# A change to a kernel

A Trainium2 kernel in raw Bass. Each change is traced through the code before it is run; then its result is given, and at the end why.

## The inputs

From the reference program:

~~~python
D_MODEL = 1024
BATCH = 1
SEQ = 512
DEPTH = 1
MIX_WIDTH = D_MODEL // 2
DN_HEADS = 4
DN_DIM = MIX_WIDTH // DN_HEADS
DN_CONV = 5
CHUNK = 64
POOL_WINDOWS = (2, 4, 8, 16)
POOL_GROUPS = 4
POOL_DIM = MIX_WIDTH // POOL_GROUPS
ML_HEADS = 4
ML_V_DIM = MIX_WIDTH // ML_HEADS
ML_QK_DIM = ML_V_DIM // 2
N_BRANCH = 3
N_EXPERTS = 32
N_GROUPS = 8
EXPERTS_PER_GROUP = N_EXPERTS // N_GROUPS
TOP_K = 2
D_EXPERT = D_MODEL // 2
MOE_BLOCK = 128
LN_EPS = 1e-5
NORM_EPS = 1e-6
SPLITS = (3 * MIX_WIDTH,
          MIX_WIDTH,
          2 * DN_HEADS,
          2 * DN_HEADS,
          MIX_WIDTH,
          ML_HEADS * ML_QK_DIM,
          ML_HEADS * ML_QK_DIM,
          MIX_WIDTH,
          MIX_WIDTH,
          2 * ML_HEADS,
          2 * ML_HEADS,
          N_BRANCH * D_MODEL)
D_IN_PROJ = sum(SPLITS)
kernel_name = 'hybrid_gdn_pool_mlstm_grouped_moe_encoder'
~~~

The reference program's inputs, by name, type and shape:

~~~text
x: float32 [1, 512, 1024]
ln_in_g: float32 [1024]
ln_in_b: float32 [1024]
w_in: float32 [1, 1024, 7200]
dn_conv_w: float32 [1, 5, 1536]
dn_a_log: float32 [1, 8]
dn_dt_bias: float32 [1, 8]
dn_norm_w: float32 [1, 512]
pool_w: float32 [1, 4, 128, 128]
pool_scale: float32 [1, 512]
ml_gate_b: float32 [1, 16]
ml_norm_w: float32 [1, 512]
w_branch: float32 [1, 3, 512, 1024]
w_out: float32 [1, 1024, 1024]
ln_mix_g: float32 [1, 1024]
ln_mix_b: float32 [1, 1024]
router_w: float32 [1024, 32]
router_b: float32 [32]
moe_w1: float32 [1, 32, 1024, 512]
moe_w3: float32 [1, 32, 1024, 512]
moe_w2: float32 [1, 32, 512, 1024]
ln_ffn_g: float32 [1, 1024]
ln_ffn_b: float32 [1, 1024]
~~~

## The kernel

This version passes the check below. Parts that the changes do not touch are left out, as marked.

~~~python
import concourse.bass as bass
from concourse import mybir
from concourse.alu_op_type import AluOpType as ALU
from contextlib import ExitStack
import numpy as np
F32 = mybir.dt.float32
F32R = mybir.dt.float32r
I32 = mybir.dt.int32
ACT = mybir.ActivationFunctionType
AX = mybir.AxisListType
P = 128
SEQ, DM = 512, 1024
NT = SEQ // P
KT = DM // P
MW = DM // 2
NH = 4
DV = MW // NH
# ... lines 18 to 27 left out
NRAW, NSPLIT = 12, 3
# ... lines 29 to 33 left out
C_Q, C_K, C_V, C_Z, C_A, C_U, C_MQ, C_MV, C_MO, C_I, C_G = (
    0, MW, 2 * MW, int(OFF[1]), int(OFF[2]), int(OFF[4]), int(OFF[5]), int(OFF[7]), int(OFF[8]), int(OFF[9]), int(OFF[11]))
BASE = 8
LEVELS = [8, 16, 32, 64]
NL = len(LEVELS)
def constants():
    i = np.arange(P)[None, :]
    j = np.arange(P)[:, None]
    upto, after = (j <= i), (j >= i)
# ... lines 43 to 48 left out
    row = np.stack([np.concatenate([token, 2 * token + k], axis=2) for k in range(2)], axis=1)
# ... lines 50 to 61 left out
        half = win // 2
# ... lines 63 to 73 left out
PRODUCTS = ((0, 0), (0, 1), (1, 0))
class Chain:
    def __init__(self, eng, sem):
        self.eng, self.sem, self.n, self.base = eng, sem, 0, 0
    def add(self, ins):
        self.n += 1
        ins.then_inc(self.sem, 1)
        return ins
    def wait(self):
        self.eng.wait_ge(self.sem, self.base + self.n)
    def link(self, ins):
        self.add(ins)
        self.wait()
# ... lines 87 to 91 left out
SM_CONV, SM_NORM, SM_W, SM_BIAS, SM_RB, SM_RW = 0, 60, 72, 328, 360, 392
SM_COLS = 392 + KT * NE
def hybrid_encoder(nc, x, ln_in_g, ln_in_b, w_in, pool_w, w_branch, w_out, ln_mix_g, ln_mix_b,
                   moe_w1, moe_w3, moe_w2, ln_ffn_g, ln_ffn_b, const, small, out):
    root = ExitStack()
    stages = [[]]
    def sem(name):
        stages[-1].append(nc.alloc_semaphore(name))
        return stages[-1][-1]
# ... lines 101 to 118 left out
    with root:
        def sb(stack, name, shape, dt=F32, side=None):
            return stack.enter_context(nc.sbuf_tensor(name, shape, dt, side=side))
        def pb(stack, name, shape=(P, 512), dt=F32):
            return stack.enter_context(nc.psum_tensor(name, list(shape), dt))
        cst = sb(root, "cst", [P, COFF["upto"][0] + 2 * DM + TE_COLS])
        sml = sb(root, "sml", [P, SM_COLS])
        epsc = sb(root, "epsc", [P, 4])
# ... lines 127 to 130 left out
        h2 = sb(root, "h2", [P, NT, DM])
        mixer = ExitStack()
        yT = sb(mixer, "yT", [P, 3, NH, SEQ])
        inputs = ExitStack()
        h_part = [sb(inputs, f"h_part{i}", [P, KT, SEQ], F32R) for i in range(2)]
# ... lines 136 to 152 left out
        w_rows = w_in.rearrange("(p k) n -> p k n", k=KT)
# ... lines 154 to 158 left out
        deltanet(nc, sem, sb, pb, cn, locals())
        next_stage()
        attention.close()
# ... lines 162 to 196 stand in the diff
    mk = v["mk"]
    kTok, vTok, beta, cum, gg, mq, mvx, mrow, acol, emx = (
        v[k] for k in ("kTok", "vTok", "beta", "cum", "gg", "mq", "mvx", "mrow", "acol", "emx"))
    ident, ones = v["ident"], v["ones"]
    st = ExitStack()
    with st:
        h = v["h2"]
        raw_rooms = [r[:, :, :, :].rearrange("p t h e -> p (t h e)").rearrange("p (k n) -> p k n", k=KT) for r in (kTok, vTok)]
        raw_rooms += [h[:, 2 * i:2 * i + 2, :].rearrange("p a b -> p (a b)").rearrange("p (k n) -> p k n", k=KT) for i in range(2)]
        wsplit = sb(st, "wsplit", [P, 2, 2, KT, 256], F32R)
        w_part = [[wsplit[:, r, i, :, :] for i in range(2)] for r in range(2)]
# ... lines 208 to 215 stand in the diff
        sp = sb(st, "sp", [P, 3, NT, 16])
        ab = sb(st, "ab", [P, NT, 32])
        others = sb(st, "others", [P, NT, 8])
# ... lines 219 to 221 left out
        vT = yT[:, 0, :, :]
        sq, nrm = sb(st, "sq", [P, 2, SEQ]), sb(st, "nrm", [P, 2, SEQ])
        tp = [pb(st, f"tp{i}") for i in range(2)]
        pj = [pb(st, f"pj{i}") for i in range(3)]
        gps = pb(st, "gps")
        rps = [pb(st, f"rps{i}") for i in range(2)]
        ident_in, const_in, small_in, ln_in = sem("ident_in"), sem("const_in"), sem("small_in"), sem("ln_in")
        x_in = [sem(f"x_in{t}") for t in range(NT)]
        rows_proj, rows_copied = sem("gate_rows_proj"), sem("gate_rows_copied")
        pw_in, h_out = sem("pw_in"), sem("h_out")
        chunk_in = [sem(f"chunk_in{i}") for i in range(2)]
# ... lines 233 to 240 stand in the diff
        conv_done, silu_done = sem("conv_done"), sem("silu_done")
        gate_abs = sem("gate_abs")
        gate_exp, gate_in, gate_ln, gates_done = sem("gate_exp"), sem("gate_in"), sem("gate_ln"), sem("gates_done")
# ... lines 244 to 251 left out
        W = 256
        starts = [at + W * i for at in (C_Q, C_K, C_V, C_MQ, C_MV, C_U, C_MO, C_Z) for i in range(2)]
# ... lines 254 to 259 stand in the diff
            else:
                eng.wait_ge(w_low_dve, c + 1 if c < POOL_LOW[0] else c + 1 - len(POOL_LOW))
        def raw_room(c):
            return raw_rooms[c if c < 2 else 2 + c % 2]
        w_rows = w_in.rearrange("(p k) n -> p k n", k=KT)
        NQKV = 12
        with nc.Block() as block:
            @block.sync
# ... lines 268 to 284 stand in the diff
                    if c >= 4:
                        wait_low(sp_, c - 2)
                    sp_.dma_start(raw_room(c), w_rows[:, :, at:at + W]).then_inc(chunk_in[c % 2], 16)
# ... lines 288 to 302 stand in the diff
                    wait_low(pe, c)
                    for m in range(2):
                        if n >= 3:
                            pe.wait_ge(proj_copied, n - 2)
                        if C_MV <= starts[c] < C_MV + MW:
                            for half in range(2):
                                t = 2 * m + half
                                for k in range(KT):
                                    for a, b in PRODUCTS:
                                        last = pe.matmul(pj[n % 3][:, W * half:W * half + W], h_part[a][:, k, t * P:(t + 1) * P],
                                                         w_part[c % 2][b][:, k, :], start=(k == 0 and a + b == 0),
                                                         stop=(k == KT - 1 and a == 1))
                        else:
                            for k in range(KT):
                                for a, b in PRODUCTS:
                                    last = pe.matmul(pj[n % 3][:, :], w_part[c % 2][a][:, k, m * P:(m + 1) * P], h_part[b][:, k, :],
                                                     start=(k == 0 and a + b == 0), stop=(k == KT - 1 and a == 1))
                        last.then_inc(proj_done, 1)
                        n += 1
                        if between is not None:
                            between(2 * (c % 2) + m)
# ... lines 324 to 330 stand in the diff
                        last = pe.matmul(rps[0][0:32, :], ws_part[a][:, k, :], h_part[b][:, k, :],
                                         start=(k == 0 and a + b == 0), stop=(k == KT - 1 and a == 1))
                last.then_inc(rows_proj, 1)
                def gate_rows(m):
                    if m == 1:
                        pe.wait_ge(rows_copied, 1)
                        for t in range(NT):
                            last = pe.transpose(gps[:, t * 32:(t + 1) * 32], nrm[0:32, 0, t * P:(t + 1) * P], ident[0:32, 0:32])
                        last.then_inc(small_proj, 1)
                chunk_pair(1, gate_rows)
# ... lines 341 to 357 left out
                def head_sum(m):
# ... lines 359 to 361 left out
                    pe.matmul(tp[m % 2][:, :], ones, sq[:, m % 2, :], start=True, stop=True).then_inc(sum_done, 1)
                def token_rows(m):
# ... lines 364 to 370 left out
                    for hd in range(NH):
                        src = qkT[:, 1, hd, :] if m < 4 else vT[:, hd, :]
                        last = pe.transpose(tp[m % 2][:, hd * P:(hd + 1) * P], src[:, t * P:(t + 1) * P], ident)
                    last.then_inc(tok_turned, 1)
                def pool_mix(g):
# ... lines 376 to 378 left out
                    pe.matmul(rps[g % 2][:, :], pw[:, g, :], yT[:, 1, g, :], start=True, stop=True).then_inc(pool_mixed, 1)
# ... lines 380 to 386 left out
                chunk_pair(5, lambda m: head_sum(4 + m))
# ... lines 388 to 390 left out
                chunk_pair(6, both_rows)
                pe.wait_ge(pw_in, 16)
                chunk_pair(7, pool_mix)
# ... lines 394 to 404 stand in the diff
                    act.wait_ge(chunk_in[c % 2], 16 * (c // 2 + 1))
# ... lines 406 to 418 stand in the diff
                def token_gates():
                    act.wait_ge(small_proj, 1)
                    act.activation(ab[:, :, :], gps[:, 0:128].rearrange("p (t n) -> p t n", t=NT), ACT.Copy).then_inc(small_copied, 1)
# ... lines 422 to 426 left out
                    act.activation(sp[:, 1, :, :], sp[:, 1, :, :], ACT.Exp, scale=-1.0).then_inc(gate_exp, 1)
                    act.activation(sml[:, SM_BIAS:SM_BIAS + 8], sml[:, SM_BIAS:SM_BIAS + 8], ACT.Exp).then_inc(gate_exp, 1)
                    act.wait_ge(gate_exp, 1)
                    act.activation(sp[:, 1, :, :], sp[:, 1, :, :], ACT.Ln, bias=1.0).then_inc(gate_ln, 1)
                def gates(n):
                    if n == 4:
                        act.wait_ge(rows_proj, 1)
                        act.activation(nrm[0:32, 0, :], rps[0][0:32, :], ACT.Copy).then_inc(rows_copied, 1)
# ... lines 435 to 437 left out
                def copy_qkv(n):
                    act.wait_ge(proj_done, n + 1)
                    if n >= 3:
                        act.wait_ge(conv_done, n - 2)
                    act.activation(raw[:, n % 3, 2:2 + SEQ], pj[n % 3][:, :], ACT.Copy).then_inc(proj_copied, 1)
# ... lines 443 to 457 left out
                for n in range(12, 16):
                    ahead(n)
                    act.wait_ge(proj_done, n + 1)
# ... lines 461 to 468 left out
                def square(m):
# ... lines 470 to 472 left out
                    act.activation(sq[:, m % 2, :], qkT[:, m // 4, m % 4, :], ACT.Square).then_inc(square_done, 1)
                def root(m):
                    act.wait_ge(sum_done, m + 1)
                    if m >= 2:
                        act.wait_ge(qk_normed, m - 1)
                    act.activation(nrm[:, m % 2, :], tp[m % 2][:, :], ACT.Sqrt, scale=(float(DV) if m < 4 else 1.0),
                                   bias=epsc[:, 1 if m < 4 else 2:(1 if m < 4 else 2) + 1]).then_inc(root_done, 1)
                def token_copy(m):
                    act.wait_ge(tok_turned, m + 1)
                    dst = (kTok if m < 4 else vTok)[:, m % 4, :, :]
                    act.activation(dst, tp[m % 2][:, :].rearrange("p (h e) -> p h e", h=NH), ACT.Copy).then_inc(tok_copied, 1)
                square(0)
                for n in range(16, 20):
                    ahead(n)
                    act.wait_ge(proj_done, n + 1)
                    heads, tiles = 2 * ((n - 16) // 2), 2 * (n % 2)
                    src = pj[n % 3][:, :].rearrange("p (t h e) -> p t h e", t=2, h=2)
# ... lines 490 to 494 left out
                for n in range(20, 24):
                    ahead(n)
                    act.wait_ge(proj_done, n + 1)
                    if n >= 21:
                        act.wait_ge(pooled, n - 20)
                    act.activation(up[:, 8:8 + SEQ], pj[n % 3][:, :], ACT.Copy).then_inc(proj_copied, 1)
# ... lines 501 to 503 left out
                for n in range(24, 28):
                    ahead(n)
                    act.wait_ge(proj_done, n + 1)
                    act.activation(yT[:, 2, n - 24, :], pj[n % 3][:, :], ACT.Sigmoid).then_inc(proj_copied, 1)
# ... lines 508 to 510 left out
                act.activation(emx[:, :, :], emx[:, :, :], ACT.Exp, scale=-1.0).then_inc(gate_exp, 1)
                for n in range(28, 32):
                    ahead(n)
                    act.wait_ge(proj_done, n + 1)
                    act.activation(yT[:, 0, n - 28, :], pj[n % 3][:, :], ACT.Silu).then_inc(proj_copied, 1)
                    g = n - 28
                    act.wait_ge(pool_mixed, g + 1)
                    act.activation(yT[:, 1, g, :], rps[g % 2][:, :], ACT.Copy,
                                   scale=sml[:, SM_NORM + 4 + g:SM_NORM + 5 + g]).then_inc(pool_done, 1)
            @block.vector
            def _(dve):
                chain = Chain(dve, dve_chain)
                dve.memset(epsc[:, 0:1], LN_EPS)
                dve.memset(epsc[:, 3:4], LN_EPS / (ALPHA * ALPHA))
                dve.memset(epsc[:, 1:2], DV * NORM_EPS)
                dve.memset(epsc[:, 2:3], NORM_EPS).then_inc(eps_set, 1)
# ... lines 527 to 548 stand in the diff
                dve.tensor_tensor(ws_part[1], sml[:, SM_W:SM_W + KT * 32].rearrange("p (k n) -> p k n", k=KT),
                                  ws_part[0].bitcast(F32), ALU.subtract).then_inc(ws_low, 1)
                def gates():
                    dve.wait_ge(small_copied, 1)
                    dve.wait_ge(small_in, 16)
                    bias = sml[:, SM_BIAS:SM_BIAS + 32]
                    chain.add(dve.tensor_tensor(sp[:, 0, :, 0:8], ab[:, :, 0:8], bc(bias[:, 8:16], 1, NT), ALU.add))
                    chain.add(dve.tensor_tensor(sp[:, 0, :, 8:16], ab[:, :, 24:32], bc(bias[:, 24:32], 1, NT), ALU.add))
                    chain.add(dve.tensor_tensor(gg[:, :, 16:24], ab[:, :, 16:24], bc(bias[:, 16:24], 1, NT), ALU.add))
# ... lines 558 to 572 left out
                    for t in range(1, NT):
                        u = NT - 1 - t
                        first = dve.tensor_tensor(others[:, t, 0:4], others[:, t - 1, 0:4], gg[:, t - 1, 8:12], ALU.add)
                        second = dve.tensor_tensor(others[:, u, 4:8], others[:, u + 1, 4:8], gg[:, u + 1, 12:16], ALU.add)
# ... lines 577 to 612 left out
                for m in range(8):
# ... lines 614 to 621 left out
                    if m % 2 == 1:
                        low(10 + m // 2)
                low(14)
                low(15)
            @block.gpsimd
            def _(pool):
                v["zero_last"](pool)
                chain = Chain(pool, pool_chain)
                pool.memset(mrow[:, :, :], 0.0).then_inc(rows_zero, 1)
# ... lines 631 to 640 stand in the diff
                    pool.tensor_tensor(w_part[c % 2][1], raw_room(c), w_part[c % 2][0].bitcast(F32), ALU.subtract).then_inc(w_low_pool, 1)
                chain.wait()
                edge = cn("edge").rearrange("p (g n) -> p g n", g=4)
                pool.wait_ge(const_in, 16)
                for g in range(4):
# ... lines 646 to 659 left out
                    pool.tensor_tensor(yT[:, 1, g, :], w, up[:, 8:8 + SEQ], ALU.subtract).then_inc(pooled, 1)
                    pool.wait_ge(pooled, g + 1)
def mlstm(nc, sem, sb, pb, cn, v):
    sml, epsc, yT, mq, mvx, mrow, acol, emx = (v[k] for k in ("sml", "epsc", "yT", "mq", "mvx", "mrow", "acol", "emx"))
    ident = v["ident"]
    st = ExitStack()
    with st:
# ... lines 667 to 672 left out
        stats, mv, rstd = sb(st, "mstats", [P, NT * NH, 6]), sb(st, "mmv", [P, NT * NH, 2]), sb(st, "mrstd", [P, NT * NH])
# ... lines 674 to 684 left out
        with nc.Block() as block:
            @block.sync
            def _(sp):
                for i, r in enumerate((1, 2)):
                    at = C_G + r * DM
                    sp.dma_start(v["gw"][i], v["w_rows"][:, :, at:at + P]).then_inc(rooms_filled, 16)
# ... lines 691 to 740 left out
            def _(act):
# ... lines 742 to 748 left out
                def exps(n):
# ... lines 750 to 753 left out
                    for j in range(NT):
                        bias = acol[:, j, 4 * d + h:4 * d + h + 1]
# ... lines 756 to 760 left out
                def absolute(n):
# ... lines 762 to 764 left out
                    for i2 in range(2):
                        src = nu[2 * (n % 2) + i2][:, 0:2 * (DV + 1)].rearrange("p (i e) -> p i e", i=2)[:, :, DV]
# ... lines 767 to 783 left out
            def _(dve):
# ... lines 785 to 801 left out
                def divide(n):
# ... lines 803 to 807 left out
                    for i2 in range(2):
                        src = nu[2 * (n % 2) + i2][:, 0:2 * (DV + 1)].rearrange("p (i e) -> p i e", i=2)[:, :, 0:DV]
# ... lines 810 to 832 left out
                def norm(h):
                    for t in range(NT):
                        g = h * NT + t
                        o = hs[:, t, h, :]
                        dve.tensor_scalar(o, o, mv[:, g, 0:1], rstd[:, g:g + 1], ALU.subtract, ALU.mult).then_inc(mnormed, 1)
# ... lines 838 to 850 left out
def deltanet(nc, sem, sb, pb, cn, v):
    sml, epsc, yT, qkT, kTok, vTok, beta, cum, gg = (
        v[k] for k in ("sml", "epsc", "yT", "qkT", "kTok", "vTok", "beta", "cum", "gg"))
    ident, ones = v["ident"], v["ones"]
    st = ExitStack()
    NB = 2 * NT
    BATCH = [(m % 2, m // 2 if m % 2 == 0 else NT - 1 - m // 2) for m in range(NB)]
    with st:
        def four(name, n):
            return sb(st, name, [P, n, NH, P])
        mt, tt, tn, at, qe = (four(name, 4) for name in ("mt", "tt", "tn", "at", "qe"))
        ot, rhs = four("ot", 2), four("rhs", 2)
        DIR_B, DIR_T = NH * BASE * BASE + BASE * BASE, NH * BASE + BASE
# ... lines 864 to 871 left out
        w_rows, w_branch = v["w_rows"], v["w_branch"]
        h_part = v["h_part"]
# ... lines 874 to 923 left out
        for step in ("read", "solve", "write"):
# ... lines 925 to 933 left out
        whole = sum(slot(op) for op in order)
# ... lines 935 to 954 left out
        def dirs(flat, first, second, n, q):
            step = second - first
# ... lines 957 to 962 left out
        with nc.Block() as block:
            @block.sync
            def _(sp):
                def load_gate(g):
                    c, r = g // 3, (1, 2, 0)[g % 3]
                    at = C_G + r * DM + c * P
# ... lines 969 to 1131 left out
            def _(act):
# ... lines 1133 to 1143 left out
                for op in order:
# ... lines 1145 to 1192 left out
                    elif kind == "norm":
# ... lines 1194 to 1201 left out
                        act.activation(tn[:, m % 4, :, :], heads(sc[m % 2]), ACT.Sqrt,
                                       scale=1.0 / DV, bias=epsc[:, 2:3]).then_inc(oroot_done, 1)
            @block.vector
            def _(dve):
# ... lines 1206 to 1212 left out
                def low(g):
                    if g >= 3 * KT:
                        return
                    dve.wait_ge(gw_high, g + 1)
                    if g >= 2:
                        dve.wait_ge(gate_done, g - 1)
                    dve.tensor_tensor(gw_part[g % 2][1], gw[g % 2], gw_part[g % 2][0].bitcast(F32), ALU.subtract).then_inc(gw_low, 1)
                low(0)
                low(1)
                for op in order:
# ... lines 1223 to 1243 left out
                    col = slice(4 * d, 4 * d + 4)
# ... lines 1245 to 1270 left out
                    elif kind == "solve_base":
                        dve.wait_ge(base_copied, m + 1)
                        for s in range(BASE - 1):
# ... lines 1274 to 1276 left out
                            row = dirs(facts, k * BASE, DIR_B + s * BASE + s + 1, n, BASE * BASE)
# ... lines 1278 to 1356 left out
def carve(room, *sizes):
    views, at = [], 0
# ... lines 1359 to 1362 left out
def back(nc, sem, sb, pb, cn, v):
    w_in, w_branch, w_out = v["w_in"], v["w_branch"], v["w_out"]
    cst, sml, epsc, yT, h2 = (v[k] for k in ("cst", "sml", "epsc", "yT", "h2"))
# ... lines 1366 to 1370 left out
    st = ExitStack()
    with st:
        with ExitStack() as first:
            hT = sb(first, "h2T", [P, KT, SEQ])
# ... lines 1375 to 1381 left out
        xg = sb(st, "xg", [SLOTS, 2, DM])
# ... lines 1383 to 1385 left out
        ys = sb(st, "ys", [SLOTS, 2, DM])
        rows_all = sb(st, "rows_all", [SLOTS, 2, NE + OVER], I32)
        flag = sb(st, "flag", [1, 1 + OVER], I32)
        gate_tok = sb(st, "gate_tok", [P, 2, NT])
        stats, mv, rstd = sb(st, "stats2", [P, NT, 2, 6]), sb(st, "mv2", [P, NT, 2]), sb(st, "rstd2", [P, NT])
# ... lines 1391 to 1396 stand in the diff
        sco, sk = sco.rearrange("p (t e) -> p t e", t=NT), sk.rearrange("p (a t) -> p a t", a=4)
        gf, bf, scratch = lng, lnb, cst[:, free_at:free_at + 2 * DM]
# ... lines 1399 to 1401 left out
        lgt, pk, hi, lo, g3, gm, gts, sums, gcol, bcol, bias = carve(
# ... lines 1403 to 1440 left out
        class Signals:
            def __init__(self, first=None):
                units = len(weight_units(NE))
                self.by_name = {}
                def put(name, total):
                    self.by_name[name] = Count(sem("moe_" + name)) if first is None else Count(first.by_name[name].sem, total)
# ... lines 1447 to 1455 left out
                     "h1_summed", "h3_summed", "silu_done", "act_done"))
        assert len(weight_units(NE)) % NRAW == 0
# ... lines 1458 to 1464 stand in the diff
        stats_ready, std_ready, h2_ready = (sem(f"ln2_{n}") for n in ("stats", "std", "h"))
        turned, turn_copied, logit_done, logit_set, score_done = (
            sem(n) for n in ("mg_turned", "mg_turn_copied", "mg_logits", "mg_logit_set", "mg_scores"))
# ... lines 1468 to 1473 left out
        fstats_ready, fstd_ready, o_ready = (sem(f"ln3_{n}") for n in ("stats", "std", "o"))
        dve_chain = sem("back_dve_chain")
        def wait(eng, count, value):
            if value > 0:
                eng.wait_ge(count.sem, count.base + value)
# ... lines 1479 to 1487 left out
        def sync_program(sp, S, count, expert, begun, between=None):
            units = weight_units(count)
            for q, (which, e, half) in enumerate(units):
                if q < begun:
                    continue
                if q >= NRAW:
                    before, eb, hb_ = units[q - NRAW]
                    if before == "w2":
                        wait(sp, S.w2_used, 2 * eb + hb_ + 1)
                    else:
                        wait(sp, S.lo_done, split_unit(eb, before, hb_) + 1)
# ... lines 1499 to 1523 left out
        def tensor_program(pe, S, count, between=None):
# ... lines 1525 to 1638 left out
        def vector_program(dve, S, count, begun=0, between=None):
            units = weight_units(count)
            def low(u):
                if u >= 4 * count:
                    return
                room, _ = place_of(units, "w1" if u % 4 < 2 else "w3", u // 4, u % 2)
                wait(dve, S.hi_done, u + 1)
                dve.tensor_tensor(wlo[:, u % NSPLIT, :], raw[:, room, :], whi[:, u % NSPLIT, :].bitcast(F32), ALU.subtract).then_inc(S.lo_done.sem, 1)
# ... lines 1647 to 1684 left out
        with nc.Block() as block:
            @block.sync
            def _(sp):
                for row, col in ((v["ln_mix_g"], gcol), (v["ln_mix_b"], bcol)):
                    sp.dma_start(col, row.rearrange("o (p k) -> (o p) k", k=KT)).then_inc(col_in, 16)
                for c in range(KT):
                    sp.dma_start(sig[:, c, :], v["kept_dram"][0, c]).then_inc(kept_in[c // 2], 16)
# ... lines 1692 to 1697 stand in the diff
                sp.wait_ge(branch_done, KT)
                for t in range(NT):
                    sp.dma_start(h2[:, t, :], v["h_dram"][t * P:(t + 1) * P, :]).then_inc(h_in[t], 16)
                for t in range(NT):
# ... lines 1702 to 1705 left out
                    sp.dma_start(v["h2_dram"][t * P:(t + 1) * P, :], h2[:, t, :]).then_inc(h2_out, 16)
                first_weights(sp, range(8, NRAW))
                def between(q):
                    if q == 6 * 8:
                        sp.wait_ge(over_ready, 1)
                        sp.dma_start(gf, v["ln_ffn_g"].to_broadcast([P, DM])).then_inc(lnf_in, 16)
                        sp.dma_start(bf, v["ln_ffn_b"].to_broadcast([P, DM])).then_inc(lnf_in, 16)
# ... lines 1713 to 1720 left out
                for t in range(NT):
                    sp.wait_ge(o_ready, t + 1)
                    sp.dma_start(v["out"][t * P:(t + 1) * P, :], h2[:, t, :]).then_inc(out_stored, 16)
                sp.wait_ge(out_stored, 16 * NT)
            @block.tensor
            def _(pe):
# ... lines 1727 to 1747 left out
                def turn(t):
                    pe.wait_ge(res_done, 2 * t + 2)
                    for half in range(2):
                        if t >= 1:
                            pe.wait_ge(turn_copied, 2 * t + half - 1)
                        for k in range(4):
                            last = pe.transpose(gp[half][:, k * P:(k + 1) * P], h2[:, t, 4 * half + k::KT], ident)
                        last.then_inc(turned, 1)
                def logits(t):
                    if t == NT - 1:
                        pe.wait_ge(logit_set, t)
                    for k in range(KT):
                        if k % 4 == 0:
                            pe.wait_ge(turn_copied, 2 * t + k // 4 + 1)
# ... lines 1762 to 1792 left out
                def between(e):
                    if e == 2:
                        pe.wait_ge(spare_done, 1)
                        for i in range(2 * NT):
                            last = pe.matmul(cp[0:SLOTS, AT_SPARE:AT_SPARE + 2 * OVER], spare_one[:, i, :],
                                             spare_table[:, i, :, :].rearrange("p c b -> p (c b)"), start=(i == 0), stop=(i == 2 * NT - 1))
                        last.then_inc(spare_summed, 1)
# ... lines 1800 to 1805 left out
            def _(act):
                for t in range(NT):
                    def copy_turned(half):
                        act.wait_ge(turned, 2 * t + half + 1)
                        act.activation(hT[:, 4 * half:4 * half + 4, t * P:(t + 1) * P],
                                       gp[half][:, :].rearrange("p (k s) -> p k s", k=4), ACT.Copy).then_inc(turn_copied, 1)
                    if t == NT - 1:
                        copy_turned(0)
                    act.wait_ge(stats_ready, t + 1)
                    act.activation(rstd[:, t:t + 1], mv[:, t, 1:2], ACT.Sqrt, bias=epsc[:, 0:1]).then_inc(std_ready, 1)
# ... lines 1816 to 1825 left out
                for t in range(NT):
                    act.wait_ge(fstats_ready, t + 1)
                    act.activation(rstd[:, t:t + 1], mv[:, t, 1:2], ACT.Sqrt, bias=epsc[:, 3:4]).then_inc(fstd_ready, 1)
            @block.vector
            def _(dve):
# ... lines 1831 to 1834 left out
                dve.wait_ge(col_in, 32)
# ... lines 1836 to 1852 left out
                def residual(t, half):
                    n = 2 * t + half
                    dve.wait_ge(out_done, n + 1)
                    r = h2[:, t, half * 512:half * 512 + 512]
                    dve.scalar_tensor_tensor(r, r, ALPHA, yp[n % 3][:, :], ALU.mult, ALU.add).then_inc(res_done, 1)
                def router_logits(t):
                    dve.wait_ge(logit_done, max(t, NT - 2) + 1)
                    dve.scalar_tensor_tensor(lgt[:, t, :], lp[:, t * NE:(t + 1) * NE], rstd[:, t:t + 1], bias,
                                             ALU.mult, ALU.add).then_inc(logit_set, 1)
                def scaled(t):
# ... lines 1863 to 1870 stand in the diff
                            router_logits(before)
                    residual(t, 1)
                    dve.wait_ge(res_done, 2 * t + 2)
                    for half in range(2):
                        chain.add(dve.bn_stats(stats[:, t, half, :], h2[:, t, 512 * half:512 * half + 512]))
                    chain.wait()
                    dve.bn_aggr(mv[:, t, :], stats[:, t, :, :]).then_inc(stats_ready, 1)
                    dve.wait_ge(stats_ready, t + 1)
                    dve.wait_ge(std_ready, t + 1)
                    chain.link(dve.reciprocal(rstd[:, t:t + 1], rstd[:, t:t + 1]))
                    if t == 0:
                        dve.wait_ge(ln_in, 32)
                    dve.wait_ge(turned, 2 * t + 2)
# ... lines 1884 to 1939 left out
                row = cn("row").rearrange("p (i c) -> p i c", c=2)
# ... lines 1941 to 2000 left out
                def between(e):
                    if e == 1:
                        spare_rows()
                    if e == 3:
                        spare_experts()
# ... lines 2006 to 2080 left out
~~~

## The check

Each version is built for the chip and then run in the instruction-level simulator with its race detector on. The run must end, and the outputs must be finite and agree with the reference within bounds. A version can fail by a data race, a semaphore race, a deadlock, NaN or inf, wrong values, a read of memory that it has not written, or a refusal by the build. The simulator fills memory that was never written with NaN and refuses most reads of bytes that still belong to an earlier tile.

## Change 1, to the kernel above

~~~diff
--- before.py
+++ after.py
@@ -162,35 +162,6 @@
         inputs.close()
         wraw = sb(root, "wraw", [P, NRAW, HALF], side="right")
         back(nc, sem, sb, pb, cn, locals())
-def layer_norm_dve(dve, chain, src, stats, mv, rstd, nmr, x_ready, stats_ready, std_ready, scale_ready,
-                   norm_ready, gmul_ready, g, ln_in, lag):
-    for step in range(NT + lag):
-        t = step
-        if t < NT:
-            x_ready(t)
-            for half in range(2):
-                chain.add(dve.bn_stats(stats[:, t, half, :], src[:, t, 512 * half:512 * half + 512]))
-            chain.wait()
-            dve.bn_aggr(mv[:, t, :], stats[:, t, :, :]).then_inc(stats_ready, 1)
-            dve.wait_ge(std_ready, t + 1)
-            chain.link(dve.reciprocal(rstd[:, t:t + 1], rstd[:, t:t + 1]))
-            dve.wait_ge(stats_ready, t + 1)
-            dve.tensor_scalar(nmr[:, t:t + 1], mv[:, t, 0:1], rstd[:, t:t + 1], -1.0, ALU.mult, ALU.mult).then_inc(scale_ready, 1)
-        t = step - lag
-        if t >= 0:
-            if t == 0:
-                dve.wait_ge(ln_in, 32)
-            dve.wait_ge(norm_ready, t + 1)
-            dve.tensor_tensor(src[:, t, :], src[:, t, :], g, ALU.mult).then_inc(gmul_ready, 1)
-def layer_norm_act(act, src, mv, rstd, nmr, eps, stats_ready, std_ready, scale_ready, norm_ready, between=None):
-    for t in range(NT):
-        if between is not None:
-            between(t)
-        act.wait_ge(stats_ready, t + 1)
-        act.activation(rstd[:, t:t + 1], mv[:, t, 1:2], ACT.Sqrt, bias=eps).then_inc(std_ready, 1)
-        act.wait_ge(scale_ready, t + 1)
-        act.activation(src[:, t, :], src[:, t, :], ACT.Identity, scale=rstd[:, t:t + 1],
-                       bias=nmr[:, t:t + 1]).then_inc(norm_ready, 1)
 def front(nc, sem, sb, pb, cn, v):
     x, w_in, small, const = v["x"], v["w_in"], v["small"], v["const"]
     cst, sml, epsc, yT, qkT = (v[k] for k in ("cst", "sml", "epsc", "yT", "qkT"))
@@ -208,8 +179,7 @@
         h_part = v["h_part"]
         wssplit = sb(st, "wssplit", [P, 2, KT, 32], F32R)
         ws_part = [wssplit[:, i, :, :] for i in range(2)]
-        lng = yT[:, 2, 0:2, :].rearrange("p a b -> p (a b)")
-        lnb = yT[:, 2, 2:4, :].rearrange("p a b -> p (a b)")
+        gcol, bcol, warm = sb(st, "gcol", [P, KT]), sb(st, "bcol", [P, KT]), sb(st, "warm", [P, 1])
         stats, mv, rstd, nmr = sb(st, "stats", [P, NT, 2, 6]), sb(st, "mv", [P, NT, 2]), sb(st, "rstd", [P, NT]), sb(st, "nmr", [P, NT])
         raw = sb(st, "raw", [P, 3, SEQ + 4])
         cv = sb(st, "cv", [P, 3, SEQ])
@@ -233,8 +203,7 @@
         eps_set, pads_set = sem("eps_set"), sem("pads_set")
         w_high, w_low_dve, w_low_pool = sem("w_high"), sem("w_low_dve"), sem("w_low_pool")
         turn_low, ws_high, ws_low = sem("h_turn_low"), sem("ws_high"), sem("ws_low")
-        stats_ready, std_ready, scale_ready, norm_ready, gmul_ready, h_ready = (
-            sem(f"ln1_{n}") for n in ("stats", "std", "scale", "norm", "gmul", "h"))
+        stats_ready, std_ready, scale_ready, norm_ready = (sem(f"ln1_{n}") for n in ("stats", "std", "scale", "norm"))
         turned, turn_copied = sem("h_turned"), sem("h_turn_copied")
         small_proj, small_copied = sem("small_proj"), sem("small_copied")
         proj_done, proj_copied = sem("proj_done"), sem("proj_copied")
@@ -254,6 +223,8 @@
         NCH = len(starts)
         POOL_LOW = range(2, 8)
         gate_banks = tp + pj + rps + [gps]
+        turns = [(half, t) for half in range(2) for t in range(NT)]
+        whole = [r[:, i, :] for r in (sq, nrm) for i in range(2)]
         def wait_low(eng, c):
             if c in POOL_LOW:
                 eng.wait_ge(w_low_pool, c - POOL_LOW[0] + 1)
@@ -268,17 +239,17 @@
             def _(sp_):
                 for t in range(NT):
                     sp_.dma_start(h[:, t, :], x[t * P:(t + 1) * P, :]).then_inc(x_in[t], 16)
-                    if t == 0:
-                        sp_.dma_start(lng, v["ln_in_g"].to_broadcast([P, DM])).then_inc(ln_in, 16)
-                        sp_.dma_start(lnb, v["ln_in_b"].to_broadcast([P, DM])).then_inc(ln_in, 16)
+                    if t == 1:
                         sp_.dma_start(cst[:, 0:P], const[:, 0:P]).then_inc(ident_in, 16)
+                for col, row in ((gcol, v["ln_in_g"]), (bcol, v["ln_in_b"])):
+                    sp_.dma_start(col[:, :], row.rearrange("o (p k) -> (o p) k", k=KT)).then_inc(ln_in, 16)
                 for c, at in enumerate(starts):
                     if c == 2:
                         sp_.dma_start(sml[:, :], small).then_inc(small_in, 16)
                         sp_.dma_start(cst[:, P:NCONST], const[:, P:]).then_inc(const_in, 16)
                         sp_.dma_start(pw[:, :, :], v["pool_w"].rearrange("g c d -> c g d")).then_inc(pw_in, 16)
                         for t in range(NT):
-                            sp_.wait_ge(h_ready, t + 1)
+                            sp_.wait_ge(norm_ready, t + 1)
                             sp_.dma_start(v["h_dram"][t * P:(t + 1) * P, :], h[:, t, :]).then_inc(h_out, 16)
                         sp_.wait_ge(h_out, 16 * NT)
                         sp_.wait_ge(turned, 2 * NT)
@@ -288,15 +259,23 @@
             @block.tensor
             def _(pe):
                 pe.wait_ge(ident_in, 16)
-                for n in range(2 * NT):
-                    t, half = n // 2, n % 2
-                    pe.wait_ge(h_ready, t + 1)
+                for n, (half, t) in enumerate(turns):
+                    pe.wait_ge(norm_ready, t + 1)
                     for k in range(4):
                         last = pe.transpose(gate_banks[n][:, k * P:(k + 1) * P], h[:, t, 4 * half + k::KT], ident)
                     last.then_inc(turned, 1)
-                pe.wait_ge(turn_copied, 2 * NT)
-                pe.wait_ge(turn_low, 2 * NT)
-                n = 0
+                pe.wait_ge(w_high, 1)
+                wait_low(pe, 0)
+                for half in range(2):
+                    pe.wait_ge(turn_low, NT * (half + 1))
+                    for m in range(2):
+                        for k in range(4 * half, 4 * half + 4):
+                            for a, b in PRODUCTS:
+                                last = pe.matmul(pj[m][:, :], w_part[0][a][:, k, m * P:(m + 1) * P], h_part[b][:, k, :],
+                                                 start=(k == 0 and a + b == 0), stop=(k == KT - 1 and a == 1))
+                        if half == 1:
+                            last.then_inc(proj_done, 1)
+                n = 2
                 def chunk(c, between=None):
                     nonlocal n
                     pe.wait_ge(w_high, c + 1)
@@ -324,7 +303,7 @@
                 def chunk_pair(c, between=None):
                     chunk(2 * c, between)
                     chunk(2 * c + 1, between)
-                chunk_pair(0)
+                chunk(1)
                 pe.wait_ge(ws_low, 1)
                 for k in range(KT):
                     for a, b in PRODUCTS:
@@ -394,11 +373,21 @@
             @block.scalar
             def _(act):
                 act.wait_ge(eps_set, 1)
-                def copy_turned(t):
-                    for half in range(2):
-                        act.wait_ge(turned, 2 * t + half + 1)
-                        act.activation(h_part[0][:, 4 * half:4 * half + 4, t * P:(t + 1) * P],
-                                       gate_banks[2 * t + half][:, :].rearrange("p (k s) -> p k s", k=4), ACT.Copy).then_inc(turn_copied, 1)
+                act.activation(warm[:, :], epsc[:, 0:1], ACT.Sqrt)
+                def root(t):
+                    act.wait_ge(stats_ready, t + 1)
+                    act.activation(rstd[:, t:t + 1], mv[:, t, 1:2], ACT.Sqrt, bias=epsc[:, 0:1]).then_inc(std_ready, 1)
+                def norm(t):
+                    act.wait_ge(scale_ready, t + 1)
+                    act.activation(h[:, t, :], h[:, t, :], ACT.Identity, scale=rstd[:, t:t + 1], bias=nmr[:, t:t + 1]).then_inc(norm_ready, 1)
+                def turned_high(n):
+                    half, t = turns[n]
+                    act.wait_ge(turned, n + 1)
+                    for k in range(4):
+                        kk = 4 * half + k
+                        last = act.activation(h_part[0][:, kk, t * P:(t + 1) * P], gate_banks[n][:, k * P:(k + 1) * P], ACT.Identity,
+                                              scale=gcol[:, kk:kk + 1], bias=bcol[:, kk:kk + 1])
+                    last.then_inc(turn_copied, 1)
                 def high(c):
                     if c >= NCH:
                         return
@@ -406,13 +395,15 @@
                     if c >= 2:
                         act.wait_ge(proj_done, 2 * (c - 1))
                     act.activation(w_part[c % 2][0], raw_room(c), ACT.Copy).then_inc(w_high, 1)
-                def before(t):
-                    if t >= 2:
-                        copy_turned(t - 2)
-                layer_norm_act(act, h, mv, rstd, nmr, epsc[:, 0:1], stats_ready, std_ready, scale_ready, norm_ready, before)
+                root(0)
+                for t in range(NT):
+                    if t + 1 < NT:
+                        root(t + 1)
+                    norm(t)
                 high(0)
-                for t in range(NT - 2, NT):
-                    copy_turned(t)
+                act.wait_ge(ln_in, 32)
+                for n in range(2 * NT):
+                    turned_high(n)
                 high(1)
                 act.wait_ge(small_in, 16)
                 act.activation(ws_part[0], sml[:, SM_W:SM_W + KT * 32].rearrange("p (k n) -> p k n", k=KT), ACT.Copy).then_inc(ws_high, 1)
@@ -527,22 +518,39 @@
                 dve.memset(raw[:, :, 0:2], 0.0)
                 dve.memset(raw[:, :, SEQ + 2:SEQ + 4], 0.0).then_inc(pads_set, 1)
                 dve.memset(mvx[:, :, :, DV:DV + 1], 1.0)
-                def x_ready(t):
+                def row_stats(t):
                     dve.wait_ge(x_in[t], 16)
-                layer_norm_dve(dve, chain, h, stats, mv, rstd, nmr, x_ready, stats_ready, std_ready, scale_ready,
-                               norm_ready, gmul_ready, lng, ln_in, 1)
+                    for half in range(2):
+                        chain.add(dve.bn_stats(stats[:, t, half, :], h[:, t, 512 * half:512 * half + 512]))
+                    chain.wait()
+                    dve.bn_aggr(mv[:, t, :], stats[:, t, :, :]).then_inc(stats_ready, 1)
+                def row_scale(t):
+                    dve.wait_ge(std_ready, t + 1)
+                    chain.link(dve.reciprocal(rstd[:, t:t + 1], rstd[:, t:t + 1]))
+                    dve.wait_ge(stats_ready, t + 1)
+                    dve.tensor_scalar(nmr[:, t:t + 1], mv[:, t, 0:1], rstd[:, t:t + 1], -1.0, ALU.mult, ALU.mult).then_inc(scale_ready, 1)
+                row_stats(0)
+                for t in range(NT):
+                    if t + 1 < NT:
+                        row_stats(t + 1)
+                    row_scale(t)
                 def low(c):
                     if c >= 2:
                         dve.wait_ge(proj_done, 2 * (c - 1))
                     dve.wait_ge(w_high, c + 1)
                     dve.tensor_tensor(w_part[c % 2][1], raw_room(c), w_part[c % 2][0].bitcast(F32), ALU.subtract).then_inc(w_low_dve, 1)
-                for n in range(2 * NT):
-                    t, half = n // 2, n % 2
-                    if n == 4:
-                        low(0)
+                low(0)
+                dve.wait_ge(ln_in, 32)
+                for n, (half, t) in enumerate(turns):
                     at = (slice(None), slice(4 * half, 4 * half + 4), slice(t * P, (t + 1) * P))
+                    full = whole[n % 4]
                     dve.wait_ge(turn_copied, n + 1)
-                    dve.tensor_tensor(h_part[1][at], gate_banks[n][:, :].rearrange("p (k s) -> p k s", k=4),
+                    for k in range(4):
+                        kk = 4 * half + k
+                        chain.add(dve.tensor_scalar(full[:, k * P:(k + 1) * P], gate_banks[n][:, k * P:(k + 1) * P],
+                                                    gcol[:, kk:kk + 1], bcol[:, kk:kk + 1], ALU.mult, ALU.add))
+                    chain.wait()
+                    dve.tensor_tensor(h_part[1][at], full.rearrange("p (k s) -> p k s", k=4),
                                       h_part[0][at].bitcast(F32), ALU.subtract).then_inc(turn_low, 1)
                 low(1)
                 dve.wait_ge(ws_high, 1)
@@ -631,10 +639,6 @@
                 pool.memset(mq[:, :, :], 0.0).then_inc(rows_zero, 1)
                 pool.memset(up[:, :], 0.0).then_inc(up_zero, 1)
                 chain.add(pool.memset(win[:, :, :], 0.0))
-                for t in range(NT):
-                    pool.wait_ge(gmul_ready, t + 1)
-                    pool.wait_ge(ln_in, 32)
-                    pool.tensor_tensor(h[:, t, :], h[:, t, :], lnb, ALU.add).then_inc(h_ready, 1)
                 for c in POOL_LOW:
                     pool.wait_ge(proj_done, 2 * (c - 1))
                     pool.wait_ge(w_high, c + 1)
@@ -1391,6 +1395,7 @@
         onek = sb(st, "onek", [P, 2, NT, NE])
         wo = raw[:, 8:12, :].rearrange("p (r a) (b n) -> p r (a b) n", r=2, n=512)
         merged = raw[:, 6:8, :].rearrange("p a (b n) -> p (a b) n", n=SEQ)
+        gin, bin_ = (hT[:, 2 * i:2 * i + 2, :].rearrange("p a b -> p (a b)") for i in range(2))
         free_at = COFF["upto"][0]
         lng, lnb = cst[:, free_at:free_at + DM], cst[:, free_at + DM:free_at + 2 * DM]
         sco, posk, sk = carve(cst[:, free_at + 2 * DM:free_at + 2 * DM + TE_COLS], TE, 2 * NT, 4 * NT)
@@ -1458,7 +1463,7 @@
         S = Signals()
         S2 = Signals(S)
         kept_in, wo_in, h_in = [sem(f"kept_in{i}") for i in range(KT // 2)], [sem(f"wo_in{i}") for i in range(2)], [sem(f"h_in{i}") for i in range(NT)]
-        ln_in, col_in, h2_out = sem("ln2_in"), sem("ln2_col_in"), sem("h2_out")
+        ln_in, lni_in, col_in, h2_out = sem("ln2_in"), sem("ln1_again_in"), sem("ln2_col_in"), sem("h2_out")
         branch_done, part_done, merged_sum = (sem("mg_" + n) for n in ("branch_done", "part_done", "merged_sum"))
         col_scaled, col_summed = sem("mg_col_scaled"), sem("mg_col_summed")
         out_done, res_done, router_set = sem("mg_out_done"), sem("mg_res_done"), sem("mg_router_set")
@@ -1692,6 +1697,8 @@
                     sp.dma_start(merged[:, c, :], v["kept_dram"][1, c]).then_inc(kept_in[c // 2], 16)
                 for half in range(2):
                     sp.dma_start(wo[:, half, :, :], w_out.rearrange("(k p) n -> p k n", p=P)[:, :, half * 512:half * 512 + 512]).then_inc(wo_in[half], 16)
+                sp.dma_start(gin, v["ln_in_g"].to_broadcast([P, DM])).then_inc(lni_in, 16)
+                sp.dma_start(bin_, v["ln_in_b"].to_broadcast([P, DM])).then_inc(lni_in, 16)
                 sp.dma_start(lng, v["ln_mix_g"].to_broadcast([P, DM])).then_inc(ln_in, 16)
                 sp.dma_start(lnb, v["ln_mix_b"].to_broadcast([P, DM])).then_inc(ln_in, 16)
                 first_weights(sp, range(6))
@@ -1863,8 +1870,11 @@
                     chain.add(dve.scalar_tensor_tensor(h2[:, t, :], h2[:, t, :], mv[:, t, 0:1], lng, ALU.subtract, ALU.mult))
                 def shifted(t):
                     dve.scalar_tensor_tensor(h2[:, t, :], h2[:, t, :], rstd[:, t:t + 1], lnb, ALU.mult, ALU.add).then_inc(h2_ready, 1)
+                dve.wait_ge(lni_in, 32)
                 for t in range(NT):
                     dve.wait_ge(h_in[t], 16)
+                    chain.link(dve.tensor_tensor(h2[:, t, :], h2[:, t, :], gin, ALU.mult))
+                    chain.link(dve.tensor_tensor(h2[:, t, :], h2[:, t, :], bin_, ALU.add))
                     residual(t, 0)
                     if t == NT - 1:
                         for before in range(t):
~~~

### Trace

1. Hunks in order.
- `layer_norm_dve` and `layer_norm_act` are removed.
- `lng`/`lnb` (views of yT[:,2]) go; `gcol`, `bcol` [P,8] and `warm` [P,1] come.
- Semaphores `gmul_ready`, `h_ready` go.
- `turns` (half-major order) and `whole` (four [P,512] views of sq, nrm) are added.
- Sync: ident load moves to t==1; gcol/bcol loads on `ln_in`; h_dram stores wait on `norm_ready`.
- Tensor: transposes in `turns` order into `gate_banks[n]`; chunk 0 is unrolled by halves of k into pj[0], pj[1]; n starts at 2.
- Scalar: warm, root, norm, turned_high with gcol/bcol.
- Vector: row_stats, row_scale, low(0), affine into `whole`, subtract.
- Pool: beta addition removed.
- back: `gin`, `bin_` views of hT, `lni_in`, two tensor_tensor per tile before residual.

2. Order of semaphores in the statistics loop. Vector: row_stats(0), row_stats(1), row_scale(0) waits std_ready 1. Scalar: root(0) waits stats_ready 1, root(1) waits 2, norm(0) waits scale_ready 1. Vector row_stats(1) does not depend on scalar. The last trip: row_scale(3) needs std_ready 4, given by root(3), which precedes norm(2); norm(2) needs scale_ready 3, from row_scale(2), needing std 3. No cycle. `stats_ready` is waited t+1 while bn_aggr(t+1) may also have incremented: row_scale(0) waits stats_ready 1 after bn_aggr(0), bn_aggr(1) were issued by one engine. VectorE is a strict FIFO, so the first increment is that of t=0.

3. Is `rstd` safe? root(t) writes rstd[t], reciprocal waits std_ready t+1, is linked, then tensor_scalar writes nmr and increments scale_ready; norm waits that. The reciprocal's completion precedes scale_ready through `chain.link`. mv[t] is read after stats_ready t+1. Closed. chain.wait after bn_stats counts all additions; base 0. Closed.

4. norm in place: h[t] is read by bn_stats, whose chain.wait precedes bn_aggr, hence stats_ready, std_ready, scale_ready. Closed. norm_ready then serves the PE and sync. h[t] is read by DMA for h_dram after norm_ready t+1. Later raw_rooms 2 and 3 (h) are overwritten at c>=2, after `h_out` 64 and `turned` 8. raw_room(2) is raw_rooms[2+0]. No other reader of h remains after `turned`. Closed.

5. warm: `act.activation(warm[:, :], epsc[:, 0:1], ACT.Sqrt)` after eps_set. eps_set is incremented by the fourth memset on the same engine; completions in order. epsc[:,0:1] was written by the first. warm is never read, written once. Does ACT.Sqrt with a default bias need a const? Other activations such as `ACT.Square` use the default. Closed.

6. Sync: gcol DMA: `row.rearrange("o (p k) -> (o p) k", k=KT)` gives [128,8], gcol[p,k] = g[8p+k]. The transpose takes h[:, t, 4*half+k::KT], i.e. column 8p+kk on partition p. So gcol[:,kk] matches, kk = 4*half+k. Matches w_rows "(p k) n". ln_in is now 2×16 = 32, and consumers wait 32 total, so both have landed. Closed.

7. Sync stores reach c==2 after c=0,1 weight loads; raw rooms for c 0,1 are kTok, vTok. norm_ready does not depend on c≥2. Closed.

8. gate_banks = tp0,tp1,pj0,pj1,pj2,rps0,rps1,gps. n=2 and 3 (half 0, t=2,3) sit in pj[0], pj[1]. Chunk 0 matmuls overwrite pj[0], pj[1] after `turn_low` 4 (half 0): low subtractions n=0..3 done, meaning vector chain reads of banks 2 and 3 done (chain.wait before the subtract) and scalar reads done (turn_copied n+1 awaited by vector). So pj0, pj1 free. pj[2] holds n=4: first used by n=2, chunk 1, m=0; by then turn_low 8 awaited. rps[0] n=5 also after turn_low 8. Closed.

9. Transposes all precede chunk 0 on PE. Does PE need anything from tp? The scalar waits turned n+1; the transposes depend only on ident_in and norm_ready. `turned` n order agrees with turns order in PE, scalar and vector. norm_ready waits go 1,2,3,4 then 1..4 again: fine.

10. Accumulation across halves: k=0, a+b==0 starts pj[0] group; then pj[1] group opens; different banks, so first_mm clears only its own bank. Half 1 continues with k 4..7; stop at k=7, a==1: PRODUCTS' last is (1,0), so stop once. proj_done incremented 2 times, m=0 then m=1. Total count remains 2 per chunk. The original chunk(0) waited w_high 1 and wait_low; both present. wait_low(pe,0): c=0 not in POOL_LOW, so w_low_dve>=1. proj_copied: n>=3 waits n-2; for n=2 none. Closed.

11. h_part[1] slices: half 0, needed k 0..3 all t, written by n=0..3. turn_low>=4 covers. h_part[0] written by scalar, turn_copied n+1 after the fourth activation; strict FIFO completions put the earlier three before. turn_low implies turn_copied seen. Closed.

12. Scalar: high(0) before turned_high: waits chunk_in[0] 16; writes w_part[0][0]. Vector low(0) waits w_high 1. Vector low(0) precedes the affine loop and depends only on high(0), which depends on norm(3). No cycle. high(1) after 8 turned_high; low(1) after the vector loop. Scalar turned_high waits only turned and ln_in. Closed.

13. The scalar and vector sharing a PSUM bank: scalar reads gate_banks[n], vector reads after turn_copied n+1. Only then. Closed. PE writes of later banks are distinct. Closed.

14. Vector affine: `full = whole[n % 4]`, a [P,512] view of sq or nrm. Reuse at n=4: subtract n=0 read whole[0]; then n=4 writes whole[0] with tensor_scalar. Is there a wait between? The subtract of n=0 increments turn_low, not chain. At n=4 vector waits turn_copied and chain.waits of n=1..3, made on later instructions than the subtract. A WAR on one engine, four groups apart; the chain waits follow in-order instructions issued after the subtract, whose completion implies it in strict FIFO. The read side is ordered. Closed.

15. sq and nrm otherwise: nrm[0:32,0] written by scalar `gates(4)` after rows_proj, which follows PE's turn_low 8, so whole[2] reads are complete. sq is written by `square` on scalar, later, after proj_done. Closed. Does a tensor_scalar with two [P,1] fp32 pointers take PSUM input: one PSUM tensor input, legal. The subtract reads SBUF full and h_part[0] bitcast, both start at partition 0. gcol/bcol same dtype. h_part[1][at] is F32R output, as before.

16. Does the split remain consistent? Scalar computes high = round(g*x+b); vector computes g*x+b in two steps, differing by fp32 rounding only; low takes the residue. Sound.

17. yT[:,2] was lng/lnb; nothing else relied on it. Pool: POOL_LOW begins with proj_done 2, w_high 3; unaffected. `chain.wait()` after still counts the win memset.

18. h_dram now holds the normalized x without gain and bias. In back, h2 = h_dram tile; gin multiply, bin_ add restore it before residual. Does anyone else read h_dram? Only the printed load in back is seen. The removed pool add and gmul are matched.

19. back: gin and bin_ are views of hT: hT[:, 0:2] and [2:4], each [P,1024]. Writers of hT: copy_turned on scalar, `hT[:, 4*half:4*half+4, t*P:...]`; half 0 covers 0..3, the bytes of gin/bin_. copy_turned(0) for t=0 waits turned 1, which follows res_done 2 (t=0). But vector then reads gin for t=1,2,3. Is the write of t=0 half 0 before these reads? turn(0) on PE waits res_done 2 only in print; after residual(0,1), transposes run, then scalar copies gp[0] to hT[:, 0:4, 0:128], columns 0..127 of rows 0..3. Gin flat columns 0..127 and 512..639 and bin_ likewise would be overwritten while vector needs gin for t=1.

20. When does copy_turned for t=0 run in scalar order? The scalar's printed loop: for t: define copy_turned; if t==NT-1, copy_turned(0) before the Sqrt; otherwise after the Sqrt, which waits stats_ready t+1. Lines 1816 onward left out presumably copy the other halves. In any case, for t=0 nothing printed waits for vector's tile 3. The PE's logits(t) waits turn_copied 2t+1, and turn(t) for t>=1 waits turn_copied 2t+half-1, i.e. turn(1) half 0 needs turn_copied 1: the copy of t=0 half 0. turn(1) runs for vector's `turned` 2t+2 wait in each tile: vector at t=1 waits `turned` 4 before finishing tile 1, which needs turn_copied 1 and 2. So the copies of tile 0 are done before vector passes tile 1's `dve.wait_ge(turned, 4)`, and then tile 2 multiplies by a gin already overwritten.

21. Could hT be a different room? `hT = sb(first, "h2T", [P, KT, SEQ])`, and gin's `hT[:, 2 * i:2 * i + 2, :]` is the same name unless rebound in left-out lines; the scalar write uses the same name. At t=2 gin columns 0..127 hold transposed tile 0, certain on every schedule: wrong h2 for tiles 2, 3. At t=1 the reads race: vector after tile 0's `turned` 2 multiplies tile 1 by gin while scalar copies hT half 0 of tile 0, triggered by the same `turned` 1. Nothing printed orders the scalar's write after the vector's read or before it. copy_turned on scalar waits only turned; vector's gin read for t=1 waits h_in[1] and chain.

22. The detector sees the unordered pair at tile 1 before the outputs are compared. The values would be wrong too, but only at the end.

23. Forecast: the front half closes. In back, scalar's `copy_turned(0)` of tile 0 writes the bytes of gin/bin_ that vector still reads for tile 1, unordered: a data race, met first. Wrong values from tile 2 rank second.

Verdict before the run: it fails with a data race (chance of passing: 4 in 100).

### Result

The version failed with a data race.

~~~text
RaceCondition: Single-core race (core 0)
READ(h2T) without proper synchronization with prior op WRITE(h2T) which is Activation instruction #380, but this READ is only synchronized with Activation instructions through #379.
Prior Instruction I-11200 : ACT Activation wait:S[mg_turned]>=1 out=[dt.float32@h2T_set:[[4096, 128], [512, 4], [1, 128]]] in=[dt.float32@gb0_set:[[512, 128], [1, 512]], 0, 1, 0] func=ActivationFunctionType.Copy  update:S[mg_turn_copied]++1
Current Instruction I-12653 : DVE TensorTensor wait:S[h_in1]>=16 out=[dt.float32@h2_set+1024:[[4096, 128], [1, 1024]]] in=[dt.float32@h2_set+1024:[[4096, 128], [1, 1024]], dt.float32@h2T_set:[[4096, 128], [1, 1024]]] op=AluOpType.mult  update:S[back_dve_chain]++1
~~~

## Trying a fix

Step 21 of the trace found this fault. Activation #380, behind `mg_turned` 1, writes turned tile 0 into `h2T`; the DVE TensorTensor behind `h_in1` still reads `gin` there for tile 1. All reads of `gin` and `bin_` must finish before `residual` releases the first turn.

~~~diff
--- before.py
+++ after.py
@@ -1876,4 +1876,5 @@
                     chain.link(dve.tensor_tensor(h2[:, t, :], h2[:, t, :], gin, ALU.mult))
                     chain.link(dve.tensor_tensor(h2[:, t, :], h2[:, t, :], bin_, ALU.add))
+                for t in range(NT):
                     residual(t, 0)
                     if t == NT - 1:
~~~

Each `chain.link` completes before the vector engine reaches `residual`, so `res_done` 2, `turned` 1 and the scalar write into `hT` follow every read of both rows. The four `h_in` loads are issued after `branch_done` and before any wait on this loop, so no cycle is visible. No space or count changes. The remaining risk is a left-out user of `hT` or `h_dram`, or a wrong value that the race hid. Chance of passing: 86 in 100.

The patched version passed the check.

The run confirms that both rows can be applied to all four tiles before the first `residual`; it was not run on a chip. The patch cures the fault. Tile 0 now waits for `h_in[3]` and all eight row operations, so those of tiles 1 to 3 no longer overlap the turns. "must finish before `residual` releases the first turn" asks more than is needed: the reads have only to finish before the first copy into `hT`, and a wait on the scalar engine could hold that copy back, provided the vector engine makes all of those reads before it waits for `std_ready` 2. Rows kept in bytes that no copy fills would need no such order.

## Why change 1 failed

A wait covers another engine's write only if the count it waits for depends on that write. At tile 1's multiplication VectorE has waited for `std_ready` 1 and `turned` 2. Both come about without the copy: `turned` is the PE's count, and `turn_copied` reports the copy.

Before the change Pool added the shift in the front, `h_dram` held the finished rows, and the printed code kept nothing in `hT` that the copies could overwrite.

The values would be wrong on a chip too: by the code, tile 1's wait for `turned` 4 needs `turn_copied` 1 and 2, so tile 2 multiplies by an overwritten `gin` (not run).

The trace in hindsight. The forecast was right, and steps 19 to 22 decided it. Step 20 leaned on left-out lines with "presumably copy the other halves"; the wait on `mg_turned` in the message settles that the copy of tile 0's first half runs on that signal. Step 18 rested on the printed load alone for other readers of `h_dram`. The second fault, wrong values from tile 2, was never met by itself; the patched version does not have it, since every read of `gin` and `bin_` comes before the first copy. The message concerned only the back. The patched version leaves the front half of the change as it was and passes, so the check as a whole bears out the front's closings, though it tested none of them alone.

To carry over. When a constant is placed in a buffer that a loop later fills, check that its last read in the loop comes before the first fill of its bytes, and that a semaphore raised after that read, directly or through another engine, holds the filling engine back until then.
